# A change to a kernel

A Trainium2 kernel in raw Bass for eight cores. Each change is traced through the code before it is run; then its result is given, and at the end why.

## The inputs

From the reference program:

~~~python
D_MODEL = 1024
BATCH = 8
SEQ = 4096
DEPTH = 1
CTX_LEN = 256
GRID_W = 64
D_RNN = 1024
N_LRU_BLOCKS = 16
LRU_BLOCK = D_RNN // N_LRU_BLOCKS
CONV_W = 4
LRU_C = 8.0
N_HEADS = 16
HEAD_DIM = 64
D_NA = N_HEADS * HEAD_DIM
WIN_R = 8
WIN_C = 16
QBLK_C = 16
KBLK_C = 32
ROPE_BASE = 10000.0
N_EXPERTS = 16
D_EXPERT = 2048
EC_CAPACITY = 2
IN_SIZES = (D_RNN, D_RNN, D_NA, D_NA, D_NA, D_MODEL, D_MODEL)
N_IN = sum(IN_SIZES)
EPS = 1e-6
NEG_INF = -1e30
def setup_inputs(seed: int = 0) -> dict:
    key = jax.random.key(seed)
    ks = jax.random.split(key, 24)
    f32 = jnp.float32
    def nrm(k, shape, fan_in):
        return jax.random.normal(k, shape, f32) * (fan_in ** -0.5)
    def small(k, shape):
        return 0.02 * jax.random.normal(k, shape, f32)
    u = jax.random.uniform(ks[14], (DEPTH, 2, D_RNN), f32, minval=0.9, maxval=0.999)
    p = u ** (1.0 / LRU_C)
    lam = jnp.log(p) - jnp.log1p(-p)
    return {
        'x': jax.random.normal(ks[0], (BATCH, SEQ, D_MODEL), f32),
        'c': jax.random.normal(ks[1], (BATCH, D_MODEL), f32),
        'ctx': jax.random.normal(ks[2], (BATCH, CTX_LEN, D_MODEL), f32),
        'c_ctx': jax.random.normal(ks[3], (D_MODEL,), f32),
        'w_mod': nrm(ks[4], (DEPTH, D_MODEL, 6 * D_MODEL), D_MODEL),
        'b_mod': small(ks[5], (DEPTH, 6 * D_MODEL)),
        'w_in': nrm(ks[6], (DEPTH, D_MODEL, N_IN), D_MODEL),
        'b_in': small(ks[7], (DEPTH, N_IN)),
        'conv_w': nrm(ks[8], (DEPTH, CONV_W, D_RNN), CONV_W),
        'conv_b': small(ks[9], (DEPTH, D_RNN)),
        'lru_wa': nrm(ks[10], (DEPTH, 2, N_LRU_BLOCKS, LRU_BLOCK, LRU_BLOCK), LRU_BLOCK),
        'lru_ba': small(ks[11], (DEPTH, 2, D_RNN)),
        'lru_wi': nrm(ks[12], (DEPTH, 2, N_LRU_BLOCKS, LRU_BLOCK, LRU_BLOCK), LRU_BLOCK),
        'lru_bi': small(ks[13], (DEPTH, 2, D_RNN)),
        'lru_lambda': lam,
        'na_rpb': 0.1 * jax.random.normal(ks[15], (DEPTH, N_HEADS, 2 * WIN_R - 1, 2 * WIN_C - 1), f32),
        'w_proj_rnn': nrm(ks[16], (DEPTH, D_RNN, D_MODEL), D_RNN),
        'w_proj_na': nrm(ks[17], (DEPTH, D_NA, D_MODEL), D_NA),
        'w_out': nrm(ks[18], (DEPTH, D_MODEL, D_MODEL), D_MODEL),
        'w_router': nrm(ks[19], (DEPTH, D_MODEL, N_EXPERTS), D_MODEL),
        'w_exp_gate': nrm(ks[20], (DEPTH, N_EXPERTS, D_MODEL, D_EXPERT), D_MODEL),
        'w_exp_up': nrm(ks[21], (DEPTH, N_EXPERTS, D_MODEL, D_EXPERT), D_MODEL),
        'w_exp_down': nrm(ks[22], (DEPTH, N_EXPERTS, D_EXPERT, D_MODEL), D_EXPERT),
        'final_norm': 1.0 + small(ks[23], (D_MODEL,)),
    }
~~~

## The kernel

This version passes the check below. Parts that the changes do not touch are left out, as marked.

~~~python
import numpy as np
from contextlib import ExitStack
import concourse.bass as bass
import concourse.mybir as mybir
from concourse.bass_utils import run_bass_kernel_spmd
import ml_dtypes
F32 = mybir.dt.float32
BF16 = mybir.dt.bfloat16
I32 = mybir.dt.int32
U16 = mybir.dt.uint16
AF = mybir.ActivationFunctionType
ALU = mybir.AluOpType
D = 1024
NLAT = 4096
NCTX = 256
TE = NLAT + NCTX
# ... lines 17 to 25 left out
        self.off = SB_LO
    def sb(self, name, n, dtype=F32):
        size = {F32: 4, I32: 4, BF16: 2, U16: 2}[dtype]
        self.off = (self.off + 31) // 32 * 32
        t = self.nc.alloc_sbuf_tensor_at(name, [128, n], dtype, offset=self.off)
        self.off += n * size
        assert self.off <= SB_HI, (name, self.off)
        return t[:, :]
# ... lines 34 to 37 left out
    def wait_ge(self, sem, value):
        if value > self.seen.get(id(sem), 0):
            self.e.wait_ge(sem, value)
            self.seen[id(sem)] = value
def spans(n0, n1, step=512):
    return [(t, min(t + step, n1)) for t in range(n0, n1, step)]
def build_nc():
# ... lines 45 to 63 left out
    binv_d = din("bin_v", [128, D])
# ... lines 65 to 84 left out
    yrT_d = dscratch("yrT_s", [8, 128, 8, 512], BF16)
    ynT_d = dscratch("ynT_s", [8, 128, 8, 512], BF16)
    vall_d = dscratch("vall_s", [TE, 8 * 129], BF16)
    xn2_d = dscratch("xn2_s", [NLAT, D], BF16)
    modb_d = dscratch("modb_s", [128, 4096], F32)
    sg_d = dscratch("sg_s", [2, 8, 128, 8, 512], BF16)
    win_v = win_d.rearrange("(k p) n -> p k n", p=128)
    wmod_v = wmod_d.rearrange("(k p) j -> p k j", p=128)
    es = ExitStack()
    with es:
# ... lines 95 to 99 left out
        banks = [psum[:, 512 * i:512 * (i + 1)] for i in range(8)]
# ... lines 101 to 106 left out
        mem = Map(nc)
# ... lines 108 to 113 left out
        xnTv = xnT.rearrange("p (k t) -> p k t", k=8)
# ... lines 115 to 134 left out
        s_xin = ring("xin_in", 4)
# ... lines 136 to 148 left out
        def sp_prep(e, w):
# ... lines 150 to 155 left out
            for ti in range(34):
                src = ctx_d[ti * 128:(ti + 1) * 128, :] if ti < 2 else x_d[(ti - 2) * 128:(ti - 1) * 128, :]
# ... lines 158 to 234 left out
        def dve_prep(e, w):
# ... lines 236 to 254 left out
            for ti in range(34):
# ... lines 256 to 264 left out
                for k in (4, 5, 6, 7):
                    hb = 1
                    w.wait_ge(p_tr, 2 * ti + hb + 1)
                    e.tensor_scalar(out=xnTv[:, k, ti * 128:(ti + 1) * 128], in0=banks[2 * (ti % 3) + hb][:, (k % 4) * 128:(k % 4 + 1) * 128],
                                    scalar1=mpv[:, s_, 8 + k:9 + k], scalar2=mpv[:, s_, k:k + 1],
                                    op0=ALU.mult, op1=ALU.add).then_inc(d_ev, 1)
                if ti in MOD_AT:
# ... lines 272 to 274 left out
                    e.tensor_tensor(out=modrow[0:2, o:o + 512], in0=banks[7][0:2, :], in1=bmrow[0:2, o:o + 512], op=ALU.add).then_inc(d_mod, 1)
            for n in (4, 5):
                w.wait_ge(p_bc, n + 1)
                e.tensor_scalar(out=modb[:, n * 512:(n + 1) * 512], in0=banks[6 + n % 2][:, :], scalar1=1.0, scalar2=None,
                                op0=ALU.add).then_inc(d_bc, 1)
# ... lines 280 to 290 stand in the diff
        cb = mem.sb("cb", 8)
        lb = mem.sb("lb", 32)
        lam = mem.sb("lam", 16)
# ... lines 294 to 299 stand in the diff
        NSG = 4
        SGT = [mem.sb("SGT%d" % i, 1024, BF16) for i in range(NSG)]
# ... lines 302 to 310 left out
        p_lt, a_lt = sem("p_lru_tile"), sem("a_lru_tile")
        a_ex = sem("a_lru_exp")
        a_xcb = sem("a_xcb")
        d_cv, d_conv = sem("d_conv_step"), sem("d_conv")
        d_ix, d_ir, d_sc = sem("d_ixc"), sem("d_iroot"), sem("d_scan")
# ... lines 316 to 319 left out
        LT = {}
# ... lines 321 to 342 left out
        NB = 8
        def sum_chunk(t1):
            return max(t1 - NCTX - 1, 0) // 1024
        def sp_lru_consts(e, w):
            for (dst, src) in ((cw, convw_d), (cb, convb_d), (lb, lrub_d), (lam, lam_d), (binl, binpp_d)):
                e.dma_start(out=dst, in_=src).then_inc(s_lc, 16)
        def sp_lru(e, w):
            for i in range(64):
                u, t = divmod(2 * i, 8)
# ... lines 352 to 357 stand in the diff
            wlv = wl.rearrange("p (k n) -> p k n", k=8)
            if j:
                w.wait_ge(p_lt, LT["g", j - 1, 7] + 1)
            e.dma_start(out=wlv[:, :, 0:128], in_=win_v[:, :, j * 128:(j + 1) * 128]).then_inc(s_wl[j % 2], 16)
            e.dma_start(out=wlv[:, :, 128:256], in_=win_v[:, :, D + j * 128:D + (j + 1) * 128]).then_inc(s_wl[j % 2], 16)
        def load_wg4(e, w, j):
            w4v = wg4[j % 2].rearrange("p (g m) -> p g m", g=4)
            if j >= 2:
                w.wait_ge(p_lt, LT["z", j - 2, 1, 0, 8] + 1)
# ... lines 367 to 369 left out
        def load_wgc(e, w, u):
            if u >= 2:
                w.wait_ge(p_lt, LT["m", 8 * u - 9] + 1)
            e.dma_start(out=wgc[u % 2].rearrange("p (k n) -> p k n", k=8),
                        in_=win_v[:, :, 5 * D + u * 128:5 * D + (u + 1) * 128]).then_inc(s_wgc[u % 2], 16)
# ... lines 375 to 379 left out
        def pool_lru(e, w):
            load_wl(e, w, 1)
            for j in range(8):
                if j < 7:
                    load_wg4(e, w, j + 1)
                    load_wgc(e, w, 2 * j + 2)
# ... lines 386 to 391 stand in the diff
                    e.tensor_tensor(out=IB[1][:, c0:c1], in0=IB[0][:, c0:c1], in1=IB[1][:, c0:c1], op=ALU.add).then_inc(q_h, 1)
                w.wait_ge(d_yb, 4 * (j + 1))
                e.dma_start(out=yrT_d[:, :, j, :].rearrange("t p c -> p t c"),
                            in_=GY[j % 2].rearrange("p (t c) -> p t c", t=8)).then_inc(s_yr, 16)
            w.wait_ge(s_yr, 128)
        def pe_lru(e, w):
            def in_proj(j):
                wlv = wl.rearrange("p (k n) -> p k n", k=8)
                w.wait_ge(s_wl[j % 2], 32 * (j // 2 + 1))
                for kind, c0, tiles in (("x", 128, ETILES), ("g", 0, LTILES)):
                    for t, (t0, t1) in enumerate(tiles):
                        g = LT[kind, j, t]
                        w.wait_ge(a_lt, g - NB + 1)
# ... lines 405 to 418 left out
            def gates(j, d_, a_):
# ... lines 420 to 422 left out
                for t, (t0, t1) in enumerate(ETILES):
                    g = LT["z", j, d_, a_, t]
                    w.wait_ge(a_lt, g - NB + 1)
                    e.matmul(banks[g % NB][:, 0:t1 - t0], lhsT=w4v[:, d_ * 2 + a_, :], rhs=XCB[:, t0:t1],
                             start=True, stop=True).then_inc(p_lt, 1)
# ... lines 428 to 436 left out
            for j in range(8):
                if j < 7:
                    in_proj(j + 1)
# ... lines 440 to 445 stand in the diff
            w.wait_ge(a_lc, 1)
            e.activation(out=cneg, in_=cneg, func=AF.Ln, bias=epsc[:, 1:2], scale=1.0).then_inc(a_lc, 1)
            def in_proj(j):
                w.wait_ge(d_conv, j)
                for t, (t0, t1) in enumerate(ETILES):
                    g = LT["x", j, t]
                    w.wait_ge(p_lt, g + 1)
                    e.activation(out=XIN[:, t0:t1], in_=banks[g % NB][:, 0:t1 - t0], func=AF.Identity,
                                 bias=binl[:, 8 + j:9 + j], scale=1.0).then_inc(a_lt, 1)
                w.wait_ge(s_yr, 16 * (j - 1))
                for t, (t0, t1) in enumerate(LTILES):
                    g = LT["g", j, t]
                    w.wait_ge(p_lt, g + 1)
                    e.activation(out=GY[j % 2][:, t0 - NCTX:t1 - NCTX], in_=banks[g % NB][:, 0:t1 - t0],
                                 func=AF.Gelu_apprx_tanh, bias=binl[:, j:j + 1], scale=1.0).then_inc(a_lt, 1)
# ... lines 461 to 512 left out
        def dve_lru(e, w):
# ... lines 514 to 545 left out
            def scan(j, d_):
# ... lines 547 to 549 left out
                w.wait_ge(d_ix, 2 * (j + 1))
                e.tensor_tensor(out=Ib, in0=Ib, in1=XR, op=ALU.mult).then_inc(d_ir, 1)
                w.wait_ge(d_ir, n + 1)
                if d_ == 0:
                    e.tensor_tensor_scan(out=Ib, data0=AA, data1=Ib, initial=0.0, op0=ALU.mult, op1=ALU.add).then_inc(d_sc, 1)
                else:
                    e.tensor_tensor_scan(out=Ib[:, 0:NCTX][:, ::-1], data0=AA[:, 0:NCTX][:, ::-1], data1=Ib[:, 0:NCTX][:, ::-1],
                                         initial=0.0, op0=ALU.mult, op1=ALU.add).then_inc(d_cv, 1)
                    steps[0] += 1
                    w.wait_ge(d_cv, steps[0])
                    e.tensor_tensor_scan(out=Ib[:, NCTX:TE][:, ::-1], data0=AA[:, NCTX:TE][:, ::-1],
                                         data1=Ib[:, NCTX:TE][:, ::-1], initial=Ib[:, 0:1],
                                         op0=ALU.mult, op1=ALU.add).then_inc(d_sc, 1)
            conv(0)
            for j in range(8):
                ixc(j)
# ... lines 566 to 611 stand in the diff
        Wr = mem.sb("Wr", 8 * D, BF16)
        Wn = mem.sb("Wn", 8 * D, BF16)
        Wo = mem.sb("Wo", 8 * D, BF16)
        modb3 = mem.sb("modb3", 4096)
        wrt = mem.sb("wrt", 128)
        assert mem.off <= m_xnT
# ... lines 618 to 624 left out
        s_wq = ring("wq_in", 2)
        s_wv, s_bv, s_rpf = sem("wv_in"), sem("bv_in"), sem("rpf_in")
        s_cs = ring("cs_in", 2)
        q_one = sem("q_vones")
        q_z = sem("q_ebzero")
        p_qk, a_qk, p_rp = sem("p_qk"), sem("a_qk"), sem("p_rot")
        q_t1, d_t2, q_rope = sem("q_cos"), sem("d_sin"), sem("q_rope")
        a_rp = sem("a_bias")
        p_vp, d_vp = sem("p_v"), sem("d_v")
        s_vst = ring("v_out", 4)
        s_v = ring("v_in", 4)
        s_vc = ring("vc_in", 2)
# ... lines 637 to 682 left out
        for G in range(NU + 4):
# ... lines 684 to 690 left out
        for G in range(NU + 12):
            if rot_at(G) is not None:
                MISC.append(("r", rot_at(G)))
            if ytr_at(G) is not None:
                MISC.append(("y", ytr_at(G)))
        MISC_N = {job: i for i, job in enumerate(MISC)}
        def misc_free(w, job):
            i = MISC_N[job]
            if i:
                kind, n = MISC[i - 1]
                if kind == "r":
# ... lines 702 to 707 stand in the diff
            return (0, 1, 1, 2)[cb]
        def qk_tile(X):
            hp, i = divmod(X, 17)
            if i == 0:
                return hp, 1, 0, NCTX
            c, which = divmod(i - 1, 2)
            return hp, which, NCTX + 512 * c, NCTX + 512 * (c + 1)
        def sp_na(e, w):
            e.dma_start(out=binn, in_=binpp_d).then_inc(s_nc, 16)
            e.dma_start(out=rperm, in_=rperm_d).then_inc(s_nc, 16)
            def load_cs(k):
                c = k % 8
                w.wait_ge(d_t2, 2 * (k - 1))
                w.wait_ge(q_t1, 2 * (k - 1))
                e.dma_start(out=CS[k % 2][:, 0:512], in_=cos_d[:, c * 512:(c + 1) * 512]).then_inc(s_cs[k % 2], 16)
                e.dma_start(out=CS[k % 2][:, 512:1024], in_=sin_d[:, c * 512:(c + 1) * 512]).then_inc(s_cs[k % 2], 16)
            def load_rpf(i):
                w.wait_ge(a_rp, i)
                e.dma_start(out=rpf, in_=rpbg_d[i // 3, :, i % 3 * 576:(i % 3 + 1) * 576]).then_inc(s_rpf, 16)
            def load_vc(hp):
                w.wait_ge(p_pv, 32 * (hp - 1))
                e.dma_start(out=VC[hp % 2].rearrange("p (t c) -> p t c", t=2),
                            in_=vall_d[0:NCTX, hp * 129:(hp + 1) * 129].rearrange("(t p) c -> p t c", p=128)).then_inc(s_vc[hp % 2], 16)
            def load_v(q):
                hp, cb = divmod(q, 4)
                w.wait_ge(p_pv, 8 * (q - NVQ + 1))
                w.wait_ge(s_v[q % 4], 64 * (q // 4))
                src = vall_d[NCTX:TE, hp * 129:(hp + 1) * 129].rearrange("(g b k) c -> b k g c", b=4, k=64)
                for b in range(4):
                    e.dma_start(out=VT[q % NVQ][b * 32:(b + 1) * 32, :].rearrange("p (g c) -> p g c", g=16),
                                in_=src[b, kcol0(cb):kcol0(cb) + 32, :, :]).then_inc(s_v[q % 4], 16)
# ... lines 739 to 764 stand in the diff
                load_cs(k)
            load_rpf(6)
            for hp in range(8):
                for u in range(48):
                    G = 48 * hp + u
                    if u == 5 and hp:
                        w.wait_ge(d_yn, 8 * hp)
                        e.dma_start(out=ynT_d[:, :, hp - 1, :].rearrange("t p c -> p t c"),
                                    in_=YN.rearrange("p (t c) -> p t c", t=8)).then_inc(s_yn, 16)
# ... lines 774 to 779 left out
                    if u % 8 == 2 and 6 * hp + u // 8 + 7 < 48:
                        load_rpf(6 * hp + u // 8 + 7)
                    if G == 48 * 7 + 8:
                        w.wait_ge(p_qk, 136)
# ... lines 784 to 786 left out
            e.dma_start(out=ynT_d[:, :, 7, :].rearrange("t p c -> p t c"),
# ... lines 788 to 803 stand in the diff
                w.wait_ge(s_cs[k % 2], 32 * (k // 2 + 1))
                w.wait_ge(q_rope, n - 1)
                e.tensor_tensor(out=T1[n % 2], in0=QF[n % 2], in1=CS[k % 2][:, 0:512], op=ALU.mult).then_inc(q_t1, 1)
            def add(n):
                hp, i = divmod(n, 16)
                c, which = divmod(i, 2)
# ... lines 810 to 812 left out
                if which == 0:
                    e.tensor_tensor(out=QR[hp % 2][:, 512 * c:512 * (c + 1)], in0=T1[n % 2], in1=T2[n % 2], op=ALU.add).then_inc(q_rope, 1)
                else:
# ... lines 816 to 818 left out
                    for cb in range(4):
                        k0 = kcol0(cb)
                        ins = e.tensor_tensor(out=kv[:, cb, :, :], in0=t1[:, :, k0:k0 + 32], in1=t2[:, :, k0:k0 + 32], op=ALU.add)
                    ins.then_inc(q_rope, 1)
            for n in range(16):
                cos(n)
# ... lines 825 to 837 stand in the diff
                    add(rot_done_at(G))
            w.wait_ge(p_qk, 136)
            for i, (dstv, src) in enumerate(((Wrv, wpr_d), (Wnv, wpn_d), (Wov, wout_d))):
                e.dma_start(out=dstv, in_=src.rearrange("(k p) n -> p k n", p=128)).then_inc(s_w3[i], 16)
        def pe_na(e, w):
            def qk_half(X, half):
                hp, which, t0, t1 = qk_tile(X)
                wv_ = wq[hp % 2].rearrange("p (k n) -> p k n", k=8)
                w.wait_ge(s_wq[hp % 2], 32 * (hp // 2 + 1))
                w.wait_ge(a_qk, X - 1)
                for k in range(4 * half, 4 * half + 4):
                    ins = e.matmul(banks[5 + X % 2][:, 0:t1 - t0], lhsT=wv_[:, k, which * 128:(which + 1) * 128],
                                   rhs=xnTv[:, k, t0:t1], start=(k == 0), stop=(k == 7))
                if half:
                    ins.then_inc(p_qk, 1)
            def rot(n):
                w.wait_ge(s_nc, 32)
# ... lines 855 to 868 stand in the diff
                b0 = 2 * (G % 2)
                Kv = KC[hp % 2]
                Kl = KB[hp % 2][:, 2048 * cb:2048 * (cb + 1)]
# ... lines 872 to 920 left out
            def y_tr(F):
# ... lines 922 to 924 left out
                for t in range(4):
                    ins = e.transpose(bkv[:, t * 128:(t + 1) * 128], YB4[F % 2][:, t * 128:(t + 1) * 128], identb)
                ins.then_inc(p_yt, 1)
            for X in range(17):
                qk_half(X, 0)
# ... lines 930 to 938 stand in the diff
                if G + 1 < NU:
                    scores(G + 1)
                if G < NU and half_at(G) is not None:
                    qk_half(*half_at(G))
                if rot_at(G) is not None:
# ... lines 944 to 948 left out
        def act_na(e, w):
# ... lines 950 to 989 left out
            for G in range(NU):
# ... lines 991 to 993 left out
                hp, u = divmod(G, 48)
                if u % 8 == 1 and hp < 7:
                    bias(6 * hp + 6 + u // 8)
        def dve_na(e, w):
            def sin(n):
                k = n // 2
                w.wait_ge(p_rp, n + 1)
# ... lines 1001 to 1017 stand in the diff
                ebv = EB[L % 5].rearrange("p (h c) -> p h c", h=2)
                tab = expb[hp % 2].rearrange("p (h t k c) -> p h t k c", h=2, t=3, k=3)[:, :, :, ctype(q % 4), :]
# ... lines 1020 to 1043 left out
            def yn(F):
                q, half = divmod(F, 2)
                hp, cb = divmod(q, 4)
                w.wait_ge(s_yn, 16 * hp)
# ... lines 1048 to 1057 stand in the diff
                if rot_done_at(G) is not None:
                    sin(rot_done_at(G))
                if local_at(G) is not None:
                    q, T = local_at(G)
                    bias_mult(8 * q + T)
                if norm_at(G) is not None:
# ... lines 1064 to 1066 left out
        mem.off = m_xnT
        yr = [mem.sb("yr%d" % i, 8 * 512, BF16) for i in range(2)]
        yn = [mem.sb("yn%d" % i, 8 * 512, BF16) for i in range(2)]
        sgr = [mem.sb("sgr%d" % i, 8 * 512, BF16) for i in range(2)]
        sgn = [mem.sb("sgn%d" % i, 8 * 512, BF16) for i in range(2)]
        M1 = [mem.sb("M1_%d" % i, 512) for i in range(2)]
        M2 = [mem.sb("M2_%d" % i, 512) for i in range(2)]
        MX = [mem.sb("MX%d" % i, 8 * 512, BF16) for i in range(2)]
# ... lines 1075 to 1083 left out
        sc2b = modb3[:, 2048:3072]
        wrtv = wrt.rearrange("p (k n) -> p k n", k=8)
# ... lines 1086 to 1091 stand in the diff
        a_q1, a_q2, d_q3, d_xq, q_xq, a_xqb = (sem(n) for n in ("a_q_sumsq", "a_q_root", "d_q_rstd", "d_xq", "q_xq", "a_xqb"))
        p_qt, a_qt, d_qt = sem("p_xqT"), sem("a_xqT"), sem("d_xqT")
        p_lg, a_lg, d_lr, d_aff = sem("p_logit"), sem("a_logit"), sem("d_esum"), sem("d_aff")
        def b_at(s, lag):
            return s - lag if 0 <= s - lag < 32 else None
        NSLOT = 40
        def sp_proj(e, w):
            def load_blk(tb):
# ... lines 1100 to 1107 stand in the diff
                ti = b_at(s, 2)
                if ti is not None:
                    w.wait_ge(d_x1, 2 * (ti - 1))
                    e.dma_start(out=xt[ti % 2], in_=x_d[ti * 128:(ti + 1) * 128, :]).then_inc(s_xt[ti % 2], 16)
                if s % 4 == 2 and 0 < s // 4 < 7:
                    load_blk(s // 4 + 1)
# ... lines 1114 to 1120 stand in the diff
                    Wp = Wrv if br == 0 else Wnv
                    w.wait_ge(s_w3[br], 16)
                    w.wait_ge(d_z, n - 3)
# ... lines 1124 to 1127 left out
            def out(ti):
                tb, s_ = divmod(ti, 4)
                mxv = MX[tb % 2].rearrange("p (k t) -> p k t", k=8)
                w.wait_ge(q_mx, 8 * (tb + 1))
# ... lines 1132 to 1138 left out
            def turn(ti):
                w.wait_ge(q_xq, ti + 1)
                w.wait_ge(a_lg, ti)
                w.wait_ge(d_qt, ti)
                for hb in range(2):
                    for kk in range(4):
                        ins = e.transpose(banks[6 + hb][:, kk * 128:(kk + 1) * 128],
                                          xq[ti % 3][:, (hb * 4 + kk) * 128:(hb * 4 + kk + 1) * 128], identf)
                    ins.then_inc(p_qt, 1)
            def logits(ti):
                xTv = xqT[ti % 2].rearrange("p (k t) -> p k t", k=8)
                w.wait_ge(s_wrt, 16)
                w.wait_ge(a_qt, ti + 1)
                w.wait_ge(d_qt, ti + 1)
                for k in range(8):
                    ins = e.matmul(banks[6][:, 0:16], lhsT=xTv[:, k, :], rhs=wrtv[:, k, :], start=(k == 0), stop=(k == 7))
                ins.then_inc(p_lg, 1)
            for s in range(NSLOT):
# ... lines 1157 to 1174 stand in the diff
                    gsrc = (sgr if br == 0 else sgn)[sl].rearrange("p (k t) -> p k t", k=8)
                    w.wait_ge(p_z, n + 1)
                    e.tensor_tensor(out=(M1 if br == 0 else M2)[c % 2], in0=banks[n % 4][:, :], in1=gsrc[:, c, :], op=ALU.mult).then_inc(d_z, 1)
            def resid(ti):
                xs = ti % 2
                w.wait_ge(s_xt[xs], 16 * (ti // 2 + 1))
                w.wait_ge(s_x1[xs], 16 * (ti // 2))
                w.wait_ge(a_q1, ti - 1)
                for hf in range(2):
                    w.wait_ge(p_o, 2 * ti + hf + 1)
                    e.tensor_tensor(out=x1[xs][:, hf * 512:(hf + 1) * 512], in0=banks[4 + hf][:, :],
                                    in1=xt[xs][:, hf * 512:(hf + 1) * 512], op=ALU.add).then_inc(d_x1, 1)
# ... lines 1187 to 1194 left out
            def turn(ti):
                w.wait_ge(p_qt, 2 * ti + 2)
                w.wait_ge(p_lg, ti - 1)
                e.tensor_copy(out=xqT[ti % 2][:, 512:1024], in_=banks[7][:, :]).then_inc(d_qt, 1)
            def affinity(ti):
                sb_ = stB[:, (ti % 8) * 2:(ti % 8) * 2 + 2]
                w.wait_ge(a_lg, ti + 1)
                e.reciprocal(out=sb_[:, 1:2], in_=sb_[:, 0:1]).then_inc(d_lr, 1)
                w.wait_ge(d_lr, ti + 1)
                e.tensor_scalar(out=affT[:, ti * 16:(ti + 1) * 16], in0=affT[:, ti * 16:(ti + 1) * 16], scalar1=sb_[:, 1:2],
# ... lines 1205 to 1216 stand in the diff
                    w.wait_ge(s_mb3, 16)
                    for k in (2 * s, 2 * s + 1):
# ... lines 1219 to 1239 stand in the diff
                    e.dma_start(out=out_d[ti * 128:(ti + 1) * 128, :], in_=x1[ti % 2]).then_inc(s_x1[ti % 2], 16)
                if b_at(s, 6) is not None:
                    ti = b_at(s, 6)
# ... lines 1243 to 1247 left out
        def act_proj(e, w):
            def sumsq(ti):
# ... lines 1250 to 1255 left out
                e.activation(out=sa[:, 1:2], in_=sa[:, 0:1], func=AF.Sqrt, bias=epsc[:, 0:1], scale=1.0 / D).then_inc(a_q2, 1)
# ... lines 1257 to 1261 left out
            def turn(ti):
                w.wait_ge(p_qt, 2 * ti + 1)
                w.wait_ge(p_lg, ti - 1)
                e.activation(out=xqT[ti % 2][:, 0:512], in_=banks[6][:, :], func=AF.Identity).then_inc(a_qt, 1)
            def expo(ti):
                sb_ = stB[:, (ti % 8) * 2:(ti % 8) * 2 + 2]
                w.wait_ge(p_lg, ti + 1)
                w.wait_ge(d_aff, ti - 7)
# ... lines 1270 to 1280 stand in the diff
        idxf = mem.sb("idxf", 64)
        idxi = mem.sb("idxi", 64, I32)
# ... lines 1283 to 1323 left out
        mem7.off = m_keep
# ... lines 1325 to 1330 left out
        mem7.off = max(mem7.off, mem.off)
# ... lines 1332 to 1343 left out
        def load_gu(e, w, ex, half):
            n = 2 * ex + half
            sl = n % 2
# ... lines 1347 to 1351 left out
        def load_d(e, w, ex, half):
            n = 2 * ex + half
            sl = n % 3
# ... lines 1355 to 1512 left out
        def pe_moe(e, w):
            def turn(ex, k):
                n = 8 * ex + k
                xev = XE[ex % 2].rearrange("p (s d) -> p s d", s=4)
                bkv = banks[k % 2].bitcast(BF16)
                w.wait_ge(s_xe[ex % 2], XE0 + 64 * (ex // 2 + 1))
                if k == 0:
                    w.wait_ge(d_slot, 3 * min(ex + 1, NE - 1) + 1)
                if k % 2:
                    w.wait_ge(d_xt, n // 2)
                else:
                    w.wait_ge(a_xt, n // 2)
                for s_ in range(4):
                    ins = e.transpose(bkv[:, s_ * 128:(s_ + 1) * 128], xev[:, s_, k * 128:(k + 1) * 128], identb)
                ins.then_inc(p_xt, 1)
            for k in range(8):
                turn(0, k)
            for ex in range(NE):
# ... lines 1531 to 1533 left out
                for f in range(16):
                    half, fc = divmod(f, 8)
# ... lines 1536 to 1612 left out
        mem.off = m_persist
        fnb = mem.sb("fnb", D)
        xo = [mem.sb("xo%d" % i, D) for i in range(8)]
        yo = [mem.sb("yo%d" % i, D) for i in range(4)]
# ... lines 1617 to 1623 stand in the diff
        d_yo, Y0 = d_xnf, 34
        def sp_final(e, w):
            e.dma_start(out=fnb, in_=fnb_d).then_inc(s_fn, 16)
            for ti in range(32):
                w.wait_ge(d_yo, Y0 + ti - 7)
                e.dma_start(out=xo[ti % 8], in_=out_d[ti * 128:(ti + 1) * 128, :]).then_inc(s_xo[ti % 8], 16)
            for i in range(4):
                w.wait_ge(s_yo[i], YO0 + 128)
        def act_final(e, w):
            for ti in range(32):
                w.wait_ge(s_xo[ti % 8], XO0[ti % 8] + 16 * (ti // 8 + 1))
                e.activation(out=junkf, in_=xo[ti % 8], func=AF.Square, accum_out=sf[:, ti:ti + 1]).then_inc(a_f1, 1)
                w.wait_ge(a_f1, F0 + ti + 1)
                e.activation(out=sf[:, 32 + ti:33 + ti], in_=sf[:, ti:ti + 1], func=AF.Sqrt, bias=epsc[:, 0:1], scale=1.0 / D).then_inc(a_f2, 1)
# ... lines 1638 to 1856 left out
~~~

## The check

Each version is built for the chip and then run in the instruction-level simulator with its race detector on. The run must end, and the outputs must be finite and agree with the reference within bounds. A version can fail by a data race, a semaphore race, a deadlock, NaN or inf, wrong values, a read of memory that it has not written, or a refusal by the build. The simulator fills memory that was never written with NaN and refuses most reads of bytes that still belong to an earlier tile. The race detector takes semaphore waits and drains, with what follows from them, as order. Queue order serves between TensorE's matmuls and transposes, except in the row-tile case below; on another engine it does not order a compute instruction's write after an earlier compute instruction's read, whatever the distance. It also counts as data races, when nothing orders them, two engines on one PSUM bank and 32-partition quadrant, reads included; two matmuls from different row tiles of one tiling mode into one bank and quadrant; and two Pool instructions in which different Q7 cores both read or both write the same 16 partitions, the cores being counted from each operand's start partition. A wait on an engine's compute instruction covers its earlier compute instructions. Most reads of SBUF or PSUM bytes last written under another tensor's name are refused, padding included.

## Change 1, to the kernel above

~~~diff
--- before.py
+++ after.py
@@ -280,11 +280,13 @@
         m_prep = mem.off
         mem.off = m_xnT
         XR = mem.sb("XR", TE)
+        m_xc = mem.off
         XC = mem.sb("XC", TE)
         AA = mem.sb("AA", TE)
         IB = [mem.sb("I0", TE), mem.sb("I1", TE)]
         XCB = mem.sb("XCB", TE, BF16)
         GY = [mem.sb("GY%d" % i, NLAT, BF16) for i in range(2)]
+        m_xin2 = mem.off
         XIN = mem.sb("XIN", TE, BF16)
         assert mem.off >= m_prep
         cw = mem.sb("cw", 32)
@@ -294,6 +296,8 @@
         cneg = mem.sb("cneg", 16)
         cneg2 = mem.sb("cneg2", 16)
         binl = mem.sb("binl", 56)
+        mem.off = (mem.off + 31) // 32 * 32
+        m_wl = mem.off
         wl = mem.sb("wl", 8 * 256, BF16)
         wg4 = [mem.sb("wg4_%d" % i, 4 * 128, BF16) for i in range(2)]
         wgc = [mem.sb("wgc%d" % i, 8 * 128, BF16) for i in range(2)]
@@ -352,6 +356,10 @@
                 w.wait_ge(a_lt, LT["m", 2 * i + 1] + 1)
                 e.dma_start(out=sg_d[u // 8, t:t + 2, :, u % 8, :].rearrange("t p c -> p t c"),
                             in_=SGT[i % NSG].rearrange("p (t c) -> p t c", t=2)).then_inc(s_sg[i % NSG], 16)
+            w.wait_ge(d_conv, 8)
+            e.dma_start(out=bvb, in_=binv_d).then_inc(s_bv, 16)
+            for j in range(NV2):
+                store_v(e, w, j)
             for i in range(NSG):
                 w.wait_ge(s_sg[i], 16 * 16)
         def load_wl(e, w, j):
@@ -386,6 +394,15 @@
                     load_wgc(e, w, 2 * j + 3)
                 if j < 6:
                     load_wl(e, w, j + 2)
+                if j == 7:
+                    w.wait_ge(p_lt, LT["g", 7, 7] + 1)
+                    load_wq(e, w, 0)
+                    w.wait_ge(d_conv, 8)
+                    for i in range(4):
+                        e.memset(VS[i], 1.0).then_inc(q_one, 1)
+                    w.wait_ge(a_xcb, 8)
+                    w.wait_ge(d_ix, 16)
+                    e.dma_start(out=WVv, in_=win_v[:, :, 4 * D:5 * D]).then_inc(s_wv, 16)
                 w.wait_ge(d_sc, 2 * (j + 1))
                 for c in range(4):
                     c0, c1 = NCTX + 1024 * c, NCTX + 1024 * (c + 1)
@@ -440,6 +457,8 @@
                 gates(j, 1, 0)
                 if j < 7:
                     block_gates(j + 1)
+            for j in range(NV2):
+                v_proj(e, w, j)
         def act_lru(e, w):
             w.wait_ge(s_lc, 80)
             e.activation(out=cneg, in_=lam, func=AF.Exp, scale=-1.0).then_inc(a_lc, 1)
@@ -566,46 +585,55 @@
                 scan(j, 0)
                 if j < 7:
                     conv(j + 1)
+                else:
+                    for v in range(8):
+                        v_evac(e, w, v)
                 scan(j, 1)
                 w.wait_ge(a_lt, LT["g", j, 7] + 1)
                 for c in range(4):
+                    if j == 7:
+                        v_evac(e, w, 8 + 2 * c)
+                        v_evac(e, w, 9 + 2 * c)
                     c0, c1 = NCTX + 1024 * c, NCTX + 1024 * (c + 1)
                     w.wait_ge(q_h, 4 * j + c + 1)
                     gy = GY[j % 2][:, 1024 * c:1024 * (c + 1)]
                     e.tensor_tensor(out=gy, in0=IB[1][:, c0:c1], in1=gy, op=ALU.mult).then_inc(d_yb, 1)
+            for v in range(16, NV2):
+                v_evac(e, w, v)
         mem.off = m_xnT
+        CS = [mem.sb("CS%d" % i, 1024) for i in range(2)]
         binn = mem.sb("binn", 56)
         rperm = mem.sb("rperm", 128, BF16)
-        CS = [mem.sb("CS%d" % i, 1024) for i in range(2)]
-        wq = [mem.sb("wq%d" % i, 8 * 256, BF16) for i in range(2)]
+        NVQ = 5
+        VT = [mem.sb("VT%d" % i, 16 * 129, BF16) for i in range(NVQ)]
+        expb = [mem.sb("expb%d" % i, 2 * 1728, BF16) for i in (1, 0)][::-1]
         QR = [mem.sb("QR%d" % i, NLAT, BF16) for i in range(2)]
+        KB = [mem.sb("KB%d" % i, 4 * 2048, BF16) for i in range(2)]
         KC = [mem.sb("KC%d" % i, NCTX, BF16) for i in range(2)]
-        KB = [mem.sb("KB%d" % i, 4 * 2048, BF16) for i in range(2)]
-        NVQ = 5
-        m_vt = mem.off
-        VT = [mem.sb("VT%d" % i, 16 * 129, BF16) for i in range(NVQ)]
         VC = [mem.sb("VC%d" % i, 2 * 129, BF16) for i in range(2)]
-        expb = [mem.sb("expb%d" % i, 2 * 1728, BF16) for i in range(2)]
-        rpf = mem.sb("rpf", 576)
-        m_eb = mem.off
-        EB = [mem.sb("EB%d" % i, 1024, BF16) for i in range(5)]
-        EC = [mem.sb("EC%d" % i, 1024, BF16) for i in range(3)]
-        QF = [mem.sb("QF%d" % i, 512, BF16) for i in range(2)]
         T1 = [mem.sb("T1_%d" % i, 512) for i in range(2)]
         T2 = [mem.sb("T2_%d" % i, 512) for i in range(2)]
+        QF = [mem.sb("QF0", 512, BF16)]
+        EC = [mem.sb("EC%d" % i, 1024, BF16) for i in range(3)]
+        YB4 = [mem.sb("YB4_%d" % i, 512, BF16) for i in range(2)]
+        assert mem.off <= m_xin2
+        mem.off = m_xin2
+        YN = mem.sb("YN", NLAT, BF16)
+        QF.append(mem.sb("QF1", 512, BF16))
         RD = mem.sb("RD", 8)
-        YB4 = [mem.sb("YB4_%d" % i, 512, BF16) for i in range(2)]
-        m_yn = mem.off
-        YN = mem.sb("YN", NLAT, BF16)
-        mem.off = m_vt + 4128
+        assert mem.off <= m_wl
+        mem.off = m_wl
+        wq = [mem.sb("wq%d" % i, 8 * 256, BF16) for i in range(2)]
+        EB = [mem.sb("EB%d" % i, 1024, BF16) for i in range(5)]
+        rpf = mem.sb("rpf", 576)
+        mem.off = m_xin2
+        bvb = mem.sb("bvb", 1024)
+        VS = [mem.sb("VS%d" % i, 516, BF16) for i in range(4)]
+        assert mem.off <= m_xin2 + 8704
+        mem.off = m_xc
         WV = mem.sb("WV", 8 * 1024, BF16)
-        assert mem.off <= m_vt + NVQ * 4128
-        mem.off = m_eb
-        bvb = mem.sb("bvb", 1024)
-        mem.off = m_yn
-        VS = [mem.sb("VS%d" % i, 516, BF16) for i in range(4)]
-        assert mem.off <= m_yn + 8192
         WVv = WV.rearrange("p (k n) -> p k n", k=8)
+        NV2 = 20
         mem.off = m_persist
         affT = mem.sb("affT", 32 * 16)
         m_aff = mem.off
@@ -702,6 +730,45 @@
                     w.wait_ge(d_t2, n + 1)
                 else:
                     w.wait_ge(d_yn, n + 1)
+        def v_bank(j):
+            return (len(LT) + j) % NB if j < NV2 else j % 4
+        def v_jobs(X):
+            return range(NV2 + X * (68 - NV2) // 17, NV2 + (X + 1) * (68 - NV2) // 17)
+        def load_wq(e, w, hp):
+            wv_ = wq[hp % 2].rearrange("p (k n) -> p k n", k=8)
+            w.wait_ge(p_qk, 17 * (hp - 1))
+            for i_, base in enumerate((2 * D, 3 * D)):
+                e.dma_start(out=wv_[:, :, i_ * 128:(i_ + 1) * 128],
+                            in_=win_v[:, :, base + hp * 128:base + (hp + 1) * 128]).then_inc(s_wq[hp % 2], 16)
+        def store_v(e, w, j):
+            half, ti = divmod(j, 34)
+            w.wait_ge(d_vp, j + 1)
+            e.dma_start(out=vall_d[ti * 128:(ti + 1) * 128, half * 516:(half + 1) * 516], in_=VS[j % 4]).then_inc(s_vst[j % 4], 16)
+        def v_proj(e, w, j):
+            half, ti = divmod(j, 34)
+            w.wait_ge(s_wv, 16)
+            if j < NV2:
+                w.wait_ge(a_lt, min(len(LT) + j - NB + 1, len(LT)))
+                w.wait_ge(d_vp, j - NB + 1)
+            elif j < NV2 + 4:
+                w.wait_ge(d_vp, NV2)
+            else:
+                w.wait_ge(d_vp, j - 3)
+            for k in range(8):
+                ins = e.matmul(banks[v_bank(j)], lhsT=xnTv[:, k, ti * 128:(ti + 1) * 128], rhs=WVv[:, k, half * 512:(half + 1) * 512],
+                               start=(k == 0), stop=(k == 7))
+            ins.then_inc(p_vp, 1)
+        def v_evac(e, w, j):
+            half = j // 34
+            w.wait_ge(s_bv, 16)
+            w.wait_ge(q_one, 4)
+            w.wait_ge(p_vp, j + 1)
+            w.wait_ge(s_vst[j % 4], 16 * (j // 4))
+            vsv = VS[j % 4].rearrange("p (n c) -> p n c", n=4)
+            pvv = banks[v_bank(j)].rearrange("p (n h c) -> p n h c", n=4, h=2)
+            bvv = bvb[:, half * 512:(half + 1) * 512].rearrange("p (n h c) -> p n h c", n=4, h=2)
+            e.tensor_tensor(out=vsv[:, :, 0:64], in0=pvv[:, :, 0, :], in1=bvv[:, :, 0, :], op=ALU.add)
+            e.tensor_tensor(out=vsv[:, :, 65:129], in0=pvv[:, :, 1, :], in1=bvv[:, :, 1, :], op=ALU.add).then_inc(d_vp, 1)
         def kcol0(cb):
             return min(max(16 * cb - 8, 0), 32)
         def ctype(cb):
@@ -739,26 +806,22 @@
             for k in range(2):
                 load_cs(k)
             load_rpf(0)
-            e.dma_start(out=bvb, in_=binv_d).then_inc(s_bv, 16)
-            for k in range(2, 8):
-                load_cs(k)
-                if k > 2:
-                    load_rpf(k - 2)
-            def store_v(j):
-                half, ti = divmod(j, 34)
-                w.wait_ge(d_vp, j + 1)
-                e.dma_start(out=vall_d[ti * 128:(ti + 1) * 128, half * 516:(half + 1) * 516], in_=VS[j % 4]).then_inc(s_vst[j % 4], 16)
-            for j in range(68):
-                store_v(j)
-                if j == 40:
+            for X in range(17):
+                if X % 2 == 0 and 4 <= X < 16:
+                    load_cs(X // 2)
+                if X % 3 == 0 and X:
+                    load_rpf(X // 3)
+                for j in v_jobs(X):
+                    store_v(e, w, j)
+                if X == 7:
                     for i in range(4):
                         w.wait_ge(s_vst[i], 16 * (9 if i < 2 else 8))
                     load_vc(0)
                     load_v(0)
+                    load_v(1)
             for i in range(4):
                 w.wait_ge(s_vst[i], 16 * 17)
             w.wait_ge(p_vp, 68)
-            load_v(1)
             load_v(2)
             load_v(3)
             for k in range(8, 10):
@@ -788,16 +851,6 @@
                         in_=YN.rearrange("p (t c) -> p t c", t=8)).then_inc(s_yn, 16)
             w.wait_ge(s_yn, 128)
         def pool_na(e, w):
-            def load_wq(hp):
-                wv_ = wq[hp % 2].rearrange("p (k n) -> p k n", k=8)
-                w.wait_ge(p_qk, 17 * (hp - 1))
-                for i_, base in enumerate((2 * D, 3 * D)):
-                    e.dma_start(out=wv_[:, :, i_ * 128:(i_ + 1) * 128],
-                                in_=win_v[:, :, base + hp * 128:base + (hp + 1) * 128]).then_inc(s_wq[hp % 2], 16)
-            load_wq(0)
-            e.dma_start(out=WVv, in_=win_v[:, :, 4 * D:5 * D]).then_inc(s_wv, 16)
-            for i in range(4):
-                e.memset(VS[i], 1.0).then_inc(q_one, 1)
             def cos(n):
                 k = n // 2
                 w.wait_ge(a_qk, 17 * (n // 16) + n % 16 + 2)
@@ -825,13 +878,13 @@
                 if n:
                     add(n - 1)
             add(15)
-            load_wq(1)
+            load_wq(e, w, 1)
             w.wait_ge(d_vp, 68)
             for i in range(5):
                 e.memset(EB[i], 0.0).then_inc(q_z, 1)
             for G in range(NU):
                 if G % 48 == 2 and G // 48 < 6:
-                    load_wq(G // 48 + 2)
+                    load_wq(e, w, G // 48 + 2)
                 if rot_at(G) is not None:
                     cos(rot_at(G))
                 if rot_done_at(G) is not None:
@@ -855,14 +908,6 @@
                 w.wait_ge(a_qk, 17 * (n // 16) + n % 16 + 2)
                 misc_free(w, ("r", n))
                 e.matmul(banks[7], lhsT=rperm, rhs=QF[n % 2], start=True, stop=True).then_inc(p_rp, 1)
-            def v_proj(j):
-                half, ti = divmod(j, 34)
-                w.wait_ge(s_wv, 16)
-                w.wait_ge(d_vp, j - 3)
-                for k in range(8):
-                    ins = e.matmul(banks[j % 4], lhsT=xnTv[:, k, ti * 128:(ti + 1) * 128], rhs=WVv[:, k, half * 512:(half + 1) * 512],
-                                   start=(k == 0), stop=(k == 7))
-                ins.then_inc(p_vp, 1)
             def scores(G):
                 hp, q, kind, i = unit(G)
                 cb = q % 4
@@ -930,9 +975,9 @@
                 qk_half(X, 1)
                 if X >= 2:
                     rot(X - 2)
+                for j in v_jobs(X):
+                    v_proj(e, w, j)
             rot(15)
-            for j in range(68):
-                v_proj(j)
             w.wait_ge(d_vp, 68)
             scores(0)
             for G in range(NU + 12):
@@ -1001,17 +1046,6 @@
                 w.wait_ge(s_cs[k % 2], 32 * (k // 2 + 1))
                 w.wait_ge(q_rope, n - 1)
                 e.tensor_tensor(out=T2[n % 2], in0=banks[7], in1=CS[k % 2][:, 512:1024], op=ALU.mult).then_inc(d_t2, 1)
-            def v_evac(j):
-                half = j // 34
-                w.wait_ge(s_bv, 16)
-                w.wait_ge(q_one, 4)
-                w.wait_ge(p_vp, j + 1)
-                w.wait_ge(s_vst[j % 4], 16 * (j // 4))
-                vsv = VS[j % 4].rearrange("p (n c) -> p n c", n=4)
-                pvv = banks[j % 4].rearrange("p (n h c) -> p n h c", n=4, h=2)
-                bvv = bvb[:, half * 512:(half + 1) * 512].rearrange("p (n h c) -> p n h c", n=4, h=2)
-                e.tensor_tensor(out=vsv[:, :, 0:64], in0=pvv[:, :, 0, :], in1=bvv[:, :, 0, :], op=ALU.add)
-                e.tensor_tensor(out=vsv[:, :, 65:129], in0=pvv[:, :, 1, :], in1=bvv[:, :, 1, :], op=ALU.add).then_inc(d_vp, 1)
             def bias_mult(L):
                 q, T = divmod(L, 8)
                 hp = q // 4
@@ -1048,10 +1082,12 @@
                 w.wait_ge(p_yt, F + 1)
                 out = YN.rearrange("p (r c) -> p r c", c=64)[:, 32 * half:32 * half + 32, 16 * cb:16 * cb + 16]
                 e.tensor_copy(out=out, in_=banks[7].bitcast(BF16)[:, 0:512].rearrange("p (r c) -> p r c", c=16)).then_inc(d_yn, 1)
-            for n in range(16):
-                sin(n)
-            for j in range(68):
-                v_evac(j)
+            for X in range(17):
+                if X >= 2:
+                    sin(X - 2)
+                for j in v_jobs(X):
+                    v_evac(e, w, j)
+            sin(15)
             for i in range(4):
                 w.wait_ge(s_vst[i], 16 * 17)
             for G in range(NU + 12):
@@ -1086,6 +1122,7 @@
         d_wo = sem("d_wout")
         s_blk = ring("blk_in", 2)
         s_xt = ring("xt_in", 2)
+        s_sgb, SGB0 = s_vc, 64
         p_z, d_z, q_mx = sem("p_z"), sem("d_z"), sem("q_mix")
         p_o, d_x1 = sem("p_out"), sem("d_x1")
         s_x1, s_xn2 = ring("x1_out", 2), ring("xn2_out", 2)
@@ -1100,8 +1137,10 @@
                 sl = tb % 2
                 w.wait_ge(p_z, 16 * (tb - 1))
                 w.wait_ge(d_z, 16 * (tb - 1))
-                for buf, src in ((yr[sl], yrT_d), (yn[sl], ynT_d), (sgr[sl], sg_d[0]), (sgn[sl], sg_d[1])):
+                for buf, src in ((yr[sl], yrT_d), (yn[sl], ynT_d)):
                     e.dma_start(out=buf.rearrange("p (k t) -> p k t", k=8), in_=src[tb]).then_inc(s_blk[sl], 16)
+                for buf, src in ((sgr[sl], sg_d[0]), (sgn[sl], sg_d[1])):
+                    e.dma_start(out=buf.rearrange("p (k t) -> p k t", k=8), in_=src[tb]).then_inc(s_sgb[sl], 16)
             load_blk(0)
             load_blk(1)
             for s in range(NSLOT):
@@ -1114,7 +1153,7 @@
         def pe_proj(e, w):
             def z(tb, c):
                 sl = tb % 2
-                w.wait_ge(s_blk[sl], 64 * (tb // 2 + 1))
+                w.wait_ge(s_blk[sl], 32 * (tb // 2 + 1))
                 for br in range(2):
                     n = 16 * tb + 2 * c + br
                     ysrc = (yr if br == 0 else yn)[sl].rearrange("p (k t) -> p k t", k=8)
@@ -1157,18 +1196,18 @@
                 tb, p = divmod(s, 4)
                 if tb < 8:
                     z(tb, 2 * p)
-                if b_at(s, 8) is not None:
-                    logits(b_at(s, 8))
+                if b_at(s, 7) is not None:
+                    turn(b_at(s, 7))
                 if tb < 8:
                     z(tb, 2 * p + 1)
                 if b_at(s, 4) is not None:
                     out(b_at(s, 4))
                 if b_at(s, 7) is not None:
-                    turn(b_at(s, 7))
+                    logits(b_at(s, 7))
         def dve_proj(e, w):
             def mix(tb, c):
                 sl = tb % 2
-                w.wait_ge(s_blk[sl], 64 * (tb // 2 + 1))
+                w.wait_ge(s_sgb[sl], SGB0 + 32 * (tb // 2 + 1))
                 w.wait_ge(q_mx, 8 * tb + c - 1)
                 for br in range(2):
                     n = 16 * tb + 2 * c + br
@@ -1205,12 +1244,15 @@
                                 scalar2=None, op0=ALU.mult).then_inc(d_aff, 1)
             for s in range(NSLOT + 1):
                 tb, p = divmod(s, 4)
+                if tb < 8:
+                    mix(tb, 2 * p)
                 if b_at(s, 5) is not None:
                     norm(b_at(s, 5))
+                if b_at(s, 7) is not None:
+                    turn(b_at(s, 7))
                 if b_at(s, 8) is not None:
-                    turn(b_at(s, 8))
+                    affinity(b_at(s, 8))
                 if tb < 8:
-                    mix(tb, 2 * p)
                     mix(tb, 2 * p + 1)
                 if s < 4:
                     w.wait_ge(s_w3[2], 16)
@@ -1219,21 +1261,22 @@
                         e.tensor_tensor(out=Wov[:, k, :], in0=Wov[:, k, :], in1=modb3[:, 0:1024], op=ALU.mult).then_inc(d_wo, 1)
                 if b_at(s, 4) is not None:
                     resid(b_at(s, 4))
-                if b_at(s, 9) is not None:
-                    affinity(b_at(s, 9))
         def pool_proj(e, w):
+            def mix(tb, c):
+                mxv = MX[tb % 2].rearrange("p (k t) -> p k t", k=8)
+                w.wait_ge(p_o, 8 * (tb - 1))
+                w.wait_ge(d_z, 16 * tb + 2 * c + 2)
+                e.tensor_tensor(out=mxv[:, c, :], in0=M1[c % 2], in1=M2[c % 2], op=ALU.add).then_inc(q_mx, 1)
             for s in range(NSLOT):
                 tb, p = divmod(s, 4)
+                if tb < 8:
+                    mix(tb, 2 * p)
                 if b_at(s, 5) is not None:
                     ti = b_at(s, 5)
                     w.wait_ge(d_xq, ti + 1)
                     e.tensor_tensor(out=xq[ti % 3], in0=xq[ti % 3], in1=sh2b, op=ALU.add).then_inc(q_xq, 1)
                 if tb < 8:
-                    mxv = MX[tb % 2].rearrange("p (k t) -> p k t", k=8)
-                    w.wait_ge(p_o, 8 * (tb - 1))
-                    for c in (2 * p, 2 * p + 1):
-                        w.wait_ge(d_z, 16 * tb + 2 * c + 2)
-                        e.tensor_tensor(out=mxv[:, c, :], in0=M1[c % 2], in1=M2[c % 2], op=ALU.add).then_inc(q_mx, 1)
+                    mix(tb, 2 * p + 1)
                 if b_at(s, 4) is not None:
                     ti = b_at(s, 4)
                     w.wait_ge(d_x1, 2 * ti + 2)
@@ -1270,11 +1313,11 @@
                 e.activation(out=affT[:, ti * 16:(ti + 1) * 16], in_=banks[6][:, 0:16], func=AF.Exp, accum_out=sb_[:, 0:1]).then_inc(a_lg, 1)
             for s in range(NSLOT + 1):
                 if b_at(s, 8) is not None:
-                    turn(b_at(s, 8))
+                    expo(b_at(s, 8))
+                if b_at(s, 7) is not None:
+                    turn(b_at(s, 7))
                 if b_at(s, 5) is not None:
                     cast(b_at(s, 5))
-                if b_at(s, 8) is not None:
-                    expo(b_at(s, 8))
                 if b_at(s, 4) is not None:
                     sumsq(b_at(s, 4))
         mem.off = m_aff
@@ -1617,7 +1660,7 @@
         junkf = mem.sb("junkf", D)
         sf = mem.sb("sf", 64)
         s_fn = sem("fn_in")
-        s_xo, XO0 = s_xin + s_blk + s_xt, (144, 144, 128, 128, 256, 256, 256, 256)
+        s_xo, XO0 = s_xin + s_blk + s_xt, (144, 144, 128, 128, 128, 128, 256, 256)
         s_yo, YO0 = s_wm, 48
         a_f1, a_f2, F0 = a_ss, a_rs, 34
         d_f3, F3 = d_rc, 36
~~~

### Trace

1. Hunks in order.
 - Adds marks m_xc (start of XC), m_xin2 (start of XIN) and m_wl (start of wl).
 - sp_lru gains the bvb load and `store_v` 0..19. pool_lru at j=7 gains `load_wq(0)`, the VS memsets and the WV load. pe_lru gains `v_proj` 0..19. dve_lru gains `v_evac` 0..19.
 - The attention buffers are laid out again. bvb and VS go over XIN, WV over XC, wq/EB/rpf from m_wl, and YN/QF1/RD from m_xin2.
 - Shared helpers: `v_bank`, `v_jobs`, `load_wq`, `store_v`, `v_proj`, `v_evac`.
 - The other 48 V jobs are interleaved with the 17 q/k tiles on SP, PE and DVE.
 - Projection: sg loads move to `s_sgb = s_vc`, s_blk thresholds fall to 32, `turn`/`logits`/`affinity` shift in slot, pool's mix is split, XO0 changes.

2. Space, relative to m_xnT. XR, XC, AA, I0 and I1 take 5 x 17408 = 87040; XCB ends at 95744; the GYs end at 112128 = m_xin2; XIN ends at 120832. With cw through binl, m_wl is 121536.
 New layout: CS ends 8192, binn/rperm 8672, VT 29312, expb 43136, QR 59520, KB 92288, KC 93312, VC about 94400, T1/T2 102592, QF0 103616, EC 109760, YB4 111808. That is 320 bytes below m_xin2, so the assert holds. From m_xin2, YN ends 120320, QF1 121344, RD 121376, below m_wl. From m_wl, wq, EB and rpf end at 142272; the old layout ended near 141792. SB_HI is not printed, and growth is about 480 bytes. No refusal shows.

3. Early loads. Is wq0 written over live wl? wq0 is 4096 bytes, exactly wl. Pool waits `p_lt, LT["g", 7, 7] + 1`, the last in_proj read. That closes it.
 WV lies in XC. Beside conv, its readers are the XCB copy and ixc; the waits are `a_xcb, 8` and `d_ix, 16`, and scan's own `d_ix, 2 * (j + 1)` confirms two increments per j. The ACT copy's lines are left out, but the count agrees with one per j.
 bvb and VS lie in XIN and wait for `d_conv, 8`, which is conv(7) since in_proj(j) waits `d_conv, j`.

4. Is there a cycle? DVE runs scan(7,0), `v_evac` 0..7, scan(7,1). The evacuations need q_one and s_wv from pool, issued before pool's `d_sc` wait. They need s_bv from SP after the "m" stores, whose PE work (`block_gates(j + 1)`, j<7) precedes gates(7). PE's `v_proj(0)` needs a_lt near its end, and ACT's last gates follow scan(7,0). The middle part of ACT's order is left out. No cycle appears.

5. PSUM at the LRU end. `v_bank(j)` is `(len(LT) + j) % 8` for j<20. `v_proj(0)` waits a_lt >= len-7, freeing tile len-8, which held the same bank. `v_proj(8)` waits d_vp >= 1 and `v_proj(19)` waits d_vp >= 12. So twelve evacuations are known finished after the last early job, and jobs 12..19 occupy all eight banks, one each.

6. What does PE write next? The prologue is `for X in range(17):` then `qk_half(X, 0)`. For X=0 it waits `s_wq[0]` >= 32, loaded earlier by pool, and `a_qk, X - 1` = -1, which is no wait. It then writes `banks[5 + X % 2]`, bank 5, with `start=(k == 0)`.
 Whatever len(LT) is, exactly one j in 12..19 has bank 5. Its DVE read is `v_evac(j)`, known finished only by d_vp >= j+1 >= 13. PE has seen 12. The `d_vp, NV2` wait is in `v_proj(20)`, issued after both halves of X=0.
 Could another wait cover it? `s_wq` comes from a DMA issued before those evacuations, so it does not. TensorE's matmul write and VectorE's read on bank 5 are therefore unordered.
 The Trainium skill's PSUM page says the chip does not arbitrate this: two engines on one bank and quadrant collide. DVE's `v_evac` 12..15 also wait for q_h, and 16..19 follow the y products, so PE is likely to be well ahead.

7. Buffers live in the prologue. VS pitch is 1032 rounded to 1056: VS0 at m_xin2+4096, then 5152, 6208, and VS3 at 7264 to 8296. QF1 follows YN at m_xin2+8192 to 9216. So VS3 and QF1 share bytes 8192..8296; the assert against 8704 does not see it.
 v_jobs(0) = 20, 21; v_jobs(1) = 22..24. Job 23 writes VS3 by DVE while q/k odd tiles fill QF1 (ACT's writing lines are left out; `cos` and `rot` read `QF[n % 2]`). Nothing printed orders `v_evac(23)` or `store_v(23)` against QF1 for n=1. A second race, or a refused read under the other name, would follow here.

8. YN over VS and bvb: DVE waits `s_vst[i], 16 * 17` before its unit loop, so that reuse closes. EB1..4 lie on SGT: pool waits `d_vp, 68`; `v_evac(24)` needs `store_v(20)`, which SP issues after the s_sg waits. Closed.

9. Projection counters. s_vc gets four 16-loads per slot = 64 = SGB0. s_blk ends at 4 x 32 = 128, and XO0 has 128 there; s_xt stays 256. PE's `logits(ti)` waits on `turn` evacuations that ACT and DVE reach in the same slot, and `turn(ti)` waits `a_lg, ti`, served by `expo(ti-1)` earlier in ACT's slot. Agrees.

10. Weighing. The bank 5 overlap (and bank 6 at X=1, where `a_qk, 0` is again no wait) lacks order on every schedule and comes first, before the QF1/VS3 overlap. Overwritten sums would also give wrong V, and the byte overlap could be refused as foreign data, but both come after the unordered PSUM accesses. The forecast is a data race on PSUM between the first q/k matmul and the late V evacuations.

Verdict before the run: it fails with a data race (chance of passing: 4 in 100).

### Result

The version failed with a data race.

~~~text
RaceCondition: Single-core race (core 0)
WRITE(QF1_125) without proper synchronization with prior op READ(VS3_139) that updates v_out3 to 96, but this WRITE only waited on v_out3 >= 80. The prior op is SDMA packets on HWDGE queue of SP (qSPDynamicHW) engines 0,1,2,3,4,5,6,7,8,9,10,11,12,13,14,15 (#141 on engine 0).
Prior Instruction I-34947 :  SP DMACopy out=[dt.bfloat16@vall_s_set+3038208:[[1032, 128], [1, 516]]] in=[dt.bfloat16@VS3_139_set:[[516, 128], [1, 516]]] queue=qSPDynamicHW mode=Copy oob_is_err=True cce_op=AluOpType.bypass single_packet=False ant_dge_precooked=True  update:S[v_out3]+=16
Current Instruction I-23842 : ACT Activation out=[dt.bfloat16@QF1_125_set:[[512, 128], [1, 512]]] in=[dt.float32@psum_set+2560:[[4096, 128], [1, 512]], dt.float32@binn_97_set+24:[[56, 128], [1, 1]], 1, 0] func=ActivationFunctionType.Identity  update:S[a_qk]++1
~~~

## Trying a fix

Step 7 found it: QF1 at m_xin2 + 8192 meets VS3's end at 8296, and `store_v(23)` raises v_out3 to 96 while ACT knows only 80. QF1 must start past VS3 and end below m_wl. Step 6's bank 5 and 6 slip is mended too.

~~~diff
--- before.py
+++ after.py
@@ -620,4 +620,5 @@
         mem.off = m_xin2
         YN = mem.sb("YN", NLAT, BF16)
+        mem.off = m_xin2 + 8320
         QF.append(mem.sb("QF1", 512, BF16))
         RD = mem.sb("RD", 8)
@@ -630,5 +631,5 @@
         bvb = mem.sb("bvb", 1024)
         VS = [mem.sb("VS%d" % i, 516, BF16) for i in range(4)]
-        assert mem.off <= m_xin2 + 8704
+        assert mem.off <= m_xin2 + 8320
         mem.off = m_xc
         WV = mem.sb("WV", 8 * 1024, BF16)
@@ -971,4 +972,5 @@
                     ins = e.transpose(bkv[:, t * 128:(t + 1) * 128], YB4[F % 2][:, t * 128:(t + 1) * 128], identb)
                 ins.then_inc(p_yt, 1)
+            w.wait_ge(d_vp, NV2)
             for X in range(17):
                 qk_half(X, 0)
~~~

QF1 takes 8320 to 9344 and RD ends at 9376, below m_wl at 9408, so VS3 is clear. QF1 now reaches further over binl, whose reads PE has seen finished through a_lt. PE's wait for 20 evacuations needs only Pool sums, stores and jobs issued earlier, so no cycle appears. The main risk is another early overwrite in the attention prologue, for example QF0 over GY0, hidden by this fault. Chance of passing: 66 in 100.

The patched version passed the check.

The pass confirms that moving QF1 past VS3 removes the shared bytes and cures the reported fault; the patched version was not run on a chip. QF1 now also lies over more of binl. The `w.wait_ge(d_vp, NV2)` in `pe_na` is likely redundant, because a join between the phases, which is not printed, seems to order those banks already. "Step 6's bank 5 and 6 slip" is unproven and rests on left-out lines. "needs only Pool sums, stores and jobs" is false: `v_evac` also waits for bvb through `s_bv` and for the memsets through `q_one`, and DVE's scans come first.

## Why change 1 failed

The rule is the message's: a DMA must be known complete before a compute instruction overwrites its source.

Before the change, VS lay over YN alone and QF had bytes of its own. YN is first written in DVE's unit loop, behind `w.wait_ge(s_vst[i], 16 * 17)`. The change put QF1 right after YN, over the last 104 bytes of VS3, and left that wait where it was, while QF1 is written among the V jobs. A chip would be harmed: the store could carry q/k data in V's last columns, and `v_evac` could overwrite QF1.

The trace in hindsight. The forecast named the right kind of failure but led with a wrong cause. The reported pair is step 7's, placed second; its bytes 8192..8296 and job 23 are right. Step 7 rested in part on ACT's left-out lines, and which tile n wrote QF1 is not printed.

Step 6's conclusion, "on bank 5 are therefore unordered", and step 10's "lacks order on every schedule" are not borne out. The reported write fills QF1, so it belongs to an even tile from X=2 on. PE had written X=0 and X=1 into banks 5 and 6 by then, and no race was reported there. The ordering line is not printed. It is likely a join between phases, since `sp_na` already loads binn and rperm over LRU buffers with no wait of its own. The trace closed that gap without marking it as left out.

Layout sums, v_jobs and counters recount correctly. The patched version lacks step 7's fault. Steps 4 and 9's closures stand with that pass.

To carry over. When buffers of overlapping lifetime are laid over one region by resetting an offset, compare the byte ranges of every pair alive together, since an assert on the region's end does not. Before calling a cross-phase access unordered, see whether older code there already relies on a join that is not printed.
